# A change to a kernel

A Trainium2 kernel in Tile for eight cores. Each change is traced through the code before it is run; then its result is given, and at the end why.

## The inputs

From the reference program:

~~~python
D_MODEL = 1024
BATCH = 1
SEQ = 512
DEPTH = 2
SB_HEADS = 4
SB_HEAD_DIM = 64
Q_BLOCK = 128
RET_HEADS = 4
RET_QK_DIM = 64
RET_V_DIM = 128
RET_CHUNK = 128
ROPE_BASE = 10000.0
POOL_GROUPS = 4
POOL_GROUP_DIM = 64
POOL_WINDOWS = (2, 4, 8, 16)
N_BRANCHES = 3
D_FF = 2816
EPS = 1e-6
SB_W = SB_HEADS * SB_HEAD_DIM
RET_QK_W = RET_HEADS * RET_QK_DIM
RET_V_W = RET_HEADS * RET_V_DIM
POOL_W = POOL_GROUPS * POOL_GROUP_DIM
SPLITS = (SB_W, SB_W, SB_W, RET_QK_W, RET_QK_W, RET_V_W, RET_V_W, POOL_W, N_BRANCHES * D_MODEL)
D_IN = SB_W * 3 + RET_QK_W * 2 + RET_V_W * 2 + POOL_W + N_BRANCHES * D_MODEL
kernel_name = "hybrid_sb_retention_pool_macaron"
_drawn_inputs = setup_float32
def setup_float32(seed: int = 0) -> dict:
    key = jax.random.key(0)
    ks = jax.random.split(key, 20)
    def w(k, shape, fan_in):
        return jax.random.normal(k, shape, jnp.float32) * (fan_in ** -0.5)
    def gain(k, shape):
        return 1.0 + 0.02 * jax.random.normal(k, shape, jnp.float32)
    return {
        "x": jax.random.normal(ks[0], (BATCH, SEQ, D_MODEL), jnp.float32),
        "g_ffn1": gain(ks[1], (DEPTH, D_MODEL)),
        "w1_ffn1": w(ks[2], (DEPTH, D_MODEL, D_FF), D_MODEL),
        "w3_ffn1": w(ks[3], (DEPTH, D_MODEL, D_FF), D_MODEL),
        "w2_ffn1": w(ks[4], (DEPTH, D_FF, D_MODEL), D_FF),
        "g_mix": gain(ks[5], (DEPTH, D_MODEL)),
        "w_in": w(ks[6], (DEPTH, D_MODEL, D_IN), D_MODEL),
        "w_branch_sb": w(ks[7], (DEPTH, SB_W, D_MODEL), SB_W),
        "w_branch_ret": w(ks[8], (DEPTH, RET_V_W, D_MODEL), RET_V_W),
        "w_branch_pool": w(ks[9], (DEPTH, POOL_W, D_MODEL), POOL_W),
        "w_pool": w(ks[10], (DEPTH, POOL_GROUPS, POOL_GROUP_DIM, POOL_GROUP_DIM), POOL_GROUP_DIM),
        "pool_scale": gain(ks[11], (DEPTH, POOL_W)),
        "w_out": w(ks[12], (DEPTH, D_MODEL, D_MODEL), D_MODEL),
        "g_ffn2": gain(ks[13], (DEPTH, D_MODEL)),
        "w1_ffn2": w(ks[14], (DEPTH, D_MODEL, D_FF), D_MODEL),
        "w3_ffn2": w(ks[15], (DEPTH, D_MODEL, D_FF), D_MODEL),
        "w2_ffn2": w(ks[16], (DEPTH, D_FF, D_MODEL), D_FF),
        "g_final": gain(ks[17], (D_MODEL,)),
    }
def setup_float32(seed=0):
    import zlib
    import numpy as np
    out = dict(_drawn_inputs(seed))
    spreads = {}
    factors = {'g_ffn1': 4.123, 'pool_scale': 20.561, 'g_ffn2': 30.424, 'g_final': 23.808, 'g_mix': 3.659}
    for name, (base, spread) in spreads.items():
        noise = np.random.default_rng([zlib.crc32(name.encode()), seed]).standard_normal(out[name].shape)
        drawn = base * np.exp(spread * noise) if base else spread * noise
        out[name] = __import__('jax').numpy.asarray(drawn.astype(out[name].dtype))
    for name, factor in factors.items():
        out[name] = (out[name] * factor).astype(out[name].dtype)
    return out
def setup_inputs():
    return {k: jnp.asarray(v).astype(jnp.bfloat16) for k, v in setup_float32(0).items()}
~~~

## The kernel

This version passes the check below. Lines that stand in the diff are not repeated here, as marked.

~~~python
import numpy as np
import ml_dtypes
import concourse.bass as bass
from concourse import mybir
BF = mybir.dt.bfloat16
F32 = mybir.dt.float32
AF = mybir.ActivationFunctionType
OP = mybir.AluOpType
GROUPS = [list(range(8))]
MESH = ("core_a", "core_b", "hbm")
D = 1024
S = 512
L = 2
NC = 2
CH = S // NC
OT = CH // 8
NB = CH // 128
FF = 352
FT = [(0, 128), (128, 128), (256, 96)]
EPS = 1e-6
def input_shard_spec():
    return {
        "w1_ffn1": (None, None, MESH), "w3_ffn1": (None, None, MESH), "w2_ffn1": (None, MESH, None),
        "w1_ffn2": (None, None, MESH), "w3_ffn2": (None, None, MESH), "w2_ffn2": (None, MESH, None),
        "w_branch_sb": (None, None, MESH), "w_branch_ret": (None, None, MESH), "w_branch_pool": (None, None, MESH),
        "w_out": (None, MESH, None),
    }
def tables():
    half = 32
    inv = 10000.0 ** (-np.arange(half) / half)
    pos = np.arange(S)
    ang = pos[:, None] * inv[None, :]
    cos = np.concatenate([np.cos(ang), np.cos(ang)], 1).T
    sin = np.concatenate([np.sin(ang), np.sin(ang)], 1).T
    kt = np.zeros((4, 128, 2, S), np.float32)
    qt = np.zeros((8, 128, 2, NC, 128), np.float32)
    for h in range(4):
        lg = np.log(1.0 - 2.0 ** (-5.0 - h))
        dec = np.exp(pos * lg)
        kt[h, :64, 0] = 1.0
        kt[h, 64:, 0] = cos / dec / 8.0
        kt[h, 64:, 1] = sin / dec / 8.0
        for p in range(2):
            for c in range(NC):
                t = c * CH + p * 128 + np.arange(128)
                qt[2 * h + p, :64, 0, c] = 0.125
                qt[2 * h + p, 64:, 0, c] = cos[:, t] * dec[t]
                qt[2 * h + p, 64:, 1, c] = sin[:, t] * dec[t]
    msk = np.zeros((2, 128, 4, 128), np.float32)
    pool = np.zeros((8, 128, 5, 128), np.float32)
    kk, qq = np.arange(128)[:, None], np.arange(128)[None, :]
    for p in range(2):
        for j in range(2):
            dq = p * 128 + qq - (j * 128 + kk)
            msk[p, :, j] = np.where(dq > 0, 0.0, -1e30)
            msk[p, :, 2 + j] = np.where(dq >= 0, 1.0, 0.0)
        for g, win in enumerate((2, 4, 8, 16)):
            for i, (c, blk) in enumerate([(0, 0), (0, 1), (1, 1), (1, 2), (1, 3)]):
                t = c * CH + p * 128 + qq
                s = blk * 128 + kk
                cnt = np.minimum(t + 1, win)
                pool[2 * g + p, :, i] = np.where((s <= t) & (s > t - win), 1.0 / cnt, 0.0) - (s == t)
    swap = np.zeros((128, 128), np.float32)
    for i in range(32):
        swap[96 + i, 64 + i] = -1.0
        swap[64 + i, 96 + i] = 1.0
    sel = np.zeros((128, 16), np.float32)
    for i in range(128):
        sel[i, i % 16] = 1.0
    sel2 = np.zeros((128, NB, OT), np.float32)
    for i in range(128):
        for b in range(NB):
            sel2[i, b, b * 16 + i % 16] = 1.0
    tri = np.where(kk > qq, -1.0, 0.0)
    cb = np.concatenate([swap, tri, np.eye(128), sel, sel2.reshape(128, -1)], 1)
    return kt, qt, msk, pool, cb.astype(np.float32)
def kernel(tc, ins, outs):
    nc = tc.nc
    out = outs[0]
    b16 = ml_dtypes.bfloat16
    kt_np, qt_np, msk_np, pool_np, cb_np = tables()
    NCB = cb_np.shape[1]
    kt_d = nc.inline_tensor(kt_np.reshape(4, 128, 2 * S), name="kt_tab")
    qt_d = nc.inline_tensor(qt_np.reshape(8, 128, 2 * NC * 128), name="qt_tab")
    mp_np = np.concatenate([np.stack([msk_np[i % 2] for i in range(8)]), pool_np], 2)
    mp_d = nc.inline_tensor(mp_np.reshape(8, 128, 9 * 128).astype(b16), name="mp_tab")
    cb_d = nc.inline_tensor(cb_np.astype(b16), name="cb_tab")
    id_d = nc.inline_tensor(np.eye(128, dtype=np.float32), name="id_tab")
    from contextlib import ExitStack
    with ExitStack() as st:
        wp = st.enter_context(tc.sbuf_pool(name="wp", bufs=1))
# ... lines 92 to 98 stand in the diff
        nc.scalar.preload_act_table_set("natural_log_exp_and_others")
        xrow = wp.tile([NC * OT, D], BF, name="xrow")
        for c in range(NC):
            dma(out=xrow[c * OT:(c + 1) * OT, :], in_=ins["x"][0, bass.ds(c * CH + pid * OT, OT), :])
        cb = wp.tile([128, NCB], BF, name="cb")
        dma(out=cb[:], in_=cb_d[:, :])
        swap, tri, ident = cb[:, 0:128], cb[:, 128:256], cb[:, 256:384]
        sel = cb[:, 384:400]
        sel2 = cb[:, 400:400 + NB * OT].rearrange("p (b t) -> p b t", b=NB)
        gains = wp.tile([48, 128], BF, name="gains")
        for i, n in enumerate(("g_ffn1", "g_mix", "g_ffn2")):
            dma(out=gains[16 * i:16 * i + 16, :], in_=ins[n][:, :].rearrange("l (a b) -> (l a) b", b=128))
        ones = wp.tile([128, 128], BF, name="ones")
        nc.vector.memset(ones[:], 1.0)
        nones = wp.tile([128, 128], BF, name="nones")
        nc.vector.memset(nones[:], -1.0)
        epsb = wp.tile([128, 2], F32, name="epsb")
        nc.vector.memset(epsb[:, 0:1], EPS)
        nc.vector.memset(epsb[:, 1:2], 1.0)
# ... lines 118 to 188 stand in the diff
        xT = [wp.tile([128, 8, OT], F32, name=f"xT{c}") for c in range(NC)]
        Q = [wp.tile([128, 2, 128], BF, name=f"Q{c}") for c in range(NC)]
        for c in range(NC):
            nc.gpsimd.memset(Q[c][:], 0.0)
        kTs = [[wp.tile([128, CH], BF, name=f"kT{l}{c}") for c in range(NC)] for l in range(L)]
        vNs = [[[wp.tile([128, 256], BF, name=f"vN{l}{c}{b}") for b in range(NB)] for c in range(NC)] for l in range(L)]
        shared = [t[:] for t in hT + yT] + [t[:] for r in rcv for t in r]
        nsem = NC * (3 * L * NB + 3 * L + L + 1)
        cc = st.enter_context(tc.collective(replica_groups=GROUPS, shared_outs=shared, sems=nsem))
        sems = iter(cc.sems)
        def bcast(dst, src, **kw):
# ... lines 200 to 252 stand in the diff
        def by_block(t):
# ... lines 254 to 274 stand in the diff
            h = hT[c]
# ... lines 276 to 296 stand in the diff
            r2 = sp.tile([128, CH], F32, name="r2", bufs=1)
            nc.vector.tensor_tensor(r1[:], kp[:, 0, :], ktab[:, 0, t0], OP.mult)
            nc.vector.tensor_tensor(r2[:], kp[:, 1, :], ktab[:, 1, t0], OP.mult)
            nc.vector.tensor_tensor(kT[:], r1[:], r2[:], OP.add)
            q1 = sp.tile([128, 128], F32, name="q1", bufs=1)
            q2 = sp.tile([128, 128], F32, name="q2", bufs=1)
            nc.vector.tensor_tensor(q1[:], qg[:, 0, :], qtab[:, 0, c, :], OP.mult)
            nc.vector.tensor_tensor(q2[:], qg[:, 2, :], qtab[:, 1, c, :], OP.mult)
            nc.vector.tensor_tensor(Q[c][0:64, 0, :], q1[0:64], q2[0:64], OP.add)
            nc.vector.tensor_tensor(Q[c][64:128, 1, :], q1[64:128], q2[64:128], OP.add)
# ... lines 307 to 404 stand in the diff
            yps = []
# ... lines 406 to 414 stand in the diff
            nc.vector.tensor_tensor(sm[:], acc[:, 0:1], acc[:, 1:2], OP.add)
            nc.scalar.activation(sm[:], sm[:], AF.Ln, scale=1.0 / D, bias=eps1[:OT])
            nc.scalar.activation(sm[:], sm[:], AF.Exp, scale=-0.5)
            o = sp.tile([OT, D], BF, name="o", bufs=1)
            for n in range(2):
                sl = slice(n * 512, (n + 1) * 512)
                nc.vector.scalar_tensor_tensor(o[:, sl], yps[n][:OT, :], sm[:], gfin[:, sl], OP.mult, OP.mult)
            na = 128 // OT
            fin = hT[c][:].rearrange("p r k t -> p r (k t)")
            bcast(fin, o[:], repeat="R t (a f) -> S (a t) R f", sizes={"a": na})
# ... lines 425 to 446 stand in the diff
~~~

## The check

Each version is built for the chip and then run in the instruction-level simulator with its race detector on. The run must end, and the outputs must be finite and agree with the reference within bounds. A version can fail by a data race, a semaphore race, a deadlock, NaN or inf, wrong values, a read of memory that it has not written, or a refusal by the build. The simulator fills memory that was never written with NaN and refuses most reads of bytes that still belong to an earlier tile. Tile gives a tile its slot at its first write; tiles of one tag take their slots in the order in which the code first writes them, while other ready work may be reordered; a deadlock over slots is found when the kernel is built.

## Change 1, to the kernel above

~~~diff
--- before.py
+++ after.py
@@ -92,7 +92,8 @@
         sp = st.enter_context(tc.sbuf_pool(name="sp", bufs=2))
         ps = st.enter_context(tc.psum_pool(name="ps", bufs=1))
         pid = nc.sync.partition_id()
-        hh = nc.sync.snap(pid // 2)
+        pida = nc.scalar.partition_id()
+        ha = nc.scalar.snap(pida // 2)
         pidv = nc.vector.partition_id()
         parv = nc.vector.snap(pidv % 2)
         dma = nc.sync.dma_start
@@ -118,71 +119,70 @@
         eps1 = epsb[:, 0:1]
         one1 = epsb[:, 1:2]
         W = [dict() for _ in range(L)]
+        adma = nc.scalar.dma_start
+        def ffn_tiles(l, f):
+            W[l][f"f{f}"] = (wp.tile([128, 8, FF], BF, name=f"w1_{l}{f}"), wp.tile([128, 8, FF], BF, name=f"w3_{l}{f}"),
+                             wp.tile([128, 3, D], BF, name=f"w2_{l}{f}"))
         def load_ffn(l, f):
-            w1 = wp.tile([128, 8, FF], BF, name=f"w1_{l}{f}")
-            w3 = wp.tile([128, 8, FF], BF, name=f"w3_{l}{f}")
-            w2 = wp.tile([128, 3, D], BF, name=f"w2_{l}{f}")
-            for t, n in ((w1, "w1"), (w3, "w3")):
-                src = ins[f"{n}_ffn{f}"][l].rearrange("(k p) n -> p k n", p=128)
-                for k0 in (0, 4):
-                    dma(out=t[:, k0:k0 + 4, :], in_=src[:, k0:k0 + 4, :])
+            w1, w3, w2 = W[l][f"f{f}"]
+            for k0 in (0, 4):
+                for t, n in ((w1, "w1"), (w3, "w3")):
+                    src = ins[f"{n}_ffn{f}"][l].rearrange("(k p) n -> p k n", p=128)
+                    yield 1.2, adma(out=t[:, k0:k0 + 4, :], in_=src[:, k0:k0 + 4, :])
             src = ins[f"w2_ffn{f}"][l]
-            dma(out=w2[:, 0:2, :], in_=src[0:256, :].rearrange("(k p) n -> p k n", p=128))
-            dma(out=w2[0:96, 2, :], in_=src[256:352, :])
-            W[l][f"f{f}"] = (w1, w3, w2)
-        def load_mix(l):
-            w = ins["w_in"][l].rearrange("(k p) n -> p k n", p=128)
-            wk = wp.tile([128, 8, 128], BF, name=f"wk{l}")
-            wv = wp.tile([128, 8, 256], BF, name=f"wv{l}")
-            wq = wp.tile([128, 8, 256], BF, name=f"wq{l}")
-            wg = wp.tile([128, 3, 8, 128], BF, name=f"wg{l}")
-            dma(out=wk[:, :, 0:64], in_=w[:, :, bass.ds(256 + hh * 64, 64)])
-            dma(out=wk[:, :, 64:128], in_=w[:, :, bass.ds(1024 + hh * 64, 64)])
-            dma(out=wv[:, :, 0:64], in_=w[:, :, bass.ds(512 + hh * 64, 64)])
-            dma(out=wv[:, :, 64:128], in_=w[:, :, bass.ds(2304 + hh * 64, 64)])
-            dma(out=wv[:, :, 128:256], in_=w[:, :, bass.ds(1280 + hh * 128, 128)])
-            dma(out=wq[:, :, 0:64], in_=w[:, :, bass.ds(hh * 64, 64)])
-            dma(out=wq[:, :, 64:128], in_=w[:, :, bass.ds(768 + hh * 64, 64)])
-            dma(out=wq[:, :, 128:256], in_=w[:, :, bass.ds(1792 + hh * 128, 128)])
-            for b in range(3):
-                dma(out=wg[:, b], in_=w[:, :, bass.ds(2560 + b * D + pid * 128, 128)])
-            wb = wp.tile([128, 12, 128], BF, name=f"wb{l}")
+            for k in range(2):
+                yield 0.73, adma(out=w2[:, k, :], in_=src[k * 128:(k + 1) * 128, :])
+            yield 0.73, adma(out=w2[0:96, 2, :], in_=src[256:352, :])
+        def mix_tiles(l):
+            t = (wp.tile([128, 8, 128], BF, name=f"wk{l}"), wp.tile([128, 8, 256], BF, name=f"wv{l}"),
+                 wp.tile([128, 8, 256], BF, name=f"wq{l}"), wp.tile([128, 3, 8, 128], BF, name=f"wg{l}"),
+                 wp.tile([128, 12, 128], BF, name=f"wb{l}"), wp.tile([128, D], BF, name=f"wo{l}"),
+                 wp.tile([128, 128], BF, name=f"wpl{l}"), wp.tile([128, 1], F32, name=f"psc{l}"))
+            wb, wpl = t[4], t[6]
             nc.gpsimd.memset(wb[64:128, 0:4, :], 0.0)
             nc.gpsimd.memset(wb[0:64, 8:12, :], 0.0)
-            dma(out=wb[0:64, 0:4, :], in_=ins["w_branch_sb"][l].rearrange("(h p) n -> p h n", p=64))
-            dma(out=wb[:, 4:8, :], in_=ins["w_branch_ret"][l].rearrange("(h p) n -> p h n", p=128))
-            dma(out=wb[64:128, 8:12, :], in_=ins["w_branch_pool"][l].rearrange("(h p) n -> p h n", p=64))
-            wo = wp.tile([128, D], BF, name=f"wo{l}")
-            dma(out=wo[:], in_=ins["w_out"][l])
-            wpl = wp.tile([128, 128], BF, name=f"wpl{l}")
             nc.gpsimd.memset(wpl[:], 0.0)
-            dma(out=wpl[64:128, 64:128], in_=ins["w_pool"][l, bass.ds(hh, 1)].rearrange("o c e -> (o c) e"))
+            W[l]["mix"] = t
+        def load_mix(l):
+            wk, wv, wq, wg, wb, wo, wpl, psc = W[l]["mix"]
+            w = ins["w_in"][l].rearrange("(k p) n -> p k n", p=128)
+            yield 0.73, adma(out=wk[:, :, 0:64], in_=w[:, :, bass.ds(256 + ha * 64, 64)])
+            yield 0.73, adma(out=wk[:, :, 64:128], in_=w[:, :, bass.ds(1024 + ha * 64, 64)])
+            yield 0.73, adma(out=wq[:, :, 0:64], in_=w[:, :, bass.ds(ha * 64, 64)])
+            yield 0.73, adma(out=wq[:, :, 64:128], in_=w[:, :, bass.ds(768 + ha * 64, 64)])
+            yield 1.46, adma(out=wq[:, :, 128:256], in_=w[:, :, bass.ds(1792 + ha * 128, 128)])
+            yield 0.73, adma(out=wv[:, :, 0:64], in_=w[:, :, bass.ds(512 + ha * 64, 64)])
+            yield 0.73, adma(out=wv[:, :, 64:128], in_=w[:, :, bass.ds(2304 + ha * 64, 64)])
+            yield 1.46, adma(out=wv[:, :, 128:256], in_=w[:, :, bass.ds(1280 + ha * 128, 128)])
+            if l == 0:
+                yield 0.73, adma(out=ktab[:].rearrange("p a b -> p (a b)"), in_=kt_d[bass.ds(ha, 1)].rearrange("o p f -> (o p) f"))
+                yield 0.5, adma(out=qtab[:].rearrange("p a b c -> p (a b c)"), in_=qt_d[bass.ds(pida, 1)].rearrange("o p f -> (o p) f"))
+                yield 0.9, adma(out=mp[:].rearrange("p a b -> p (a b)"), in_=mp_d[bass.ds(pida, 1)].rearrange("o p f -> (o p) f"))
+            yield 0.1, adma(out=wpl[64:128, 64:128], in_=ins["w_pool"][l, bass.ds(ha, 1)].rearrange("o c e -> (o c) e"))
             pscb = wp.tile([128, 1], BF, name=f"pscb{l}")
-            psc = wp.tile([128, 1], F32, name=f"psc{l}")
-            dma(out=pscb[64:128, :], in_=ins["pool_scale"][l, bass.ds(hh * 64, 64)].rearrange("(p o) -> p o", o=1))
+            yield 0.1, adma(out=pscb[64:128, :], in_=ins["pool_scale"][l, bass.ds(ha * 64, 64)].rearrange("(p o) -> p o", o=1))
             nc.gpsimd.tensor_copy(psc[64:128, :], pscb[64:128, :])
-            W[l]["mix"] = (wk, wv, wq, wg, wb, wo, wpl, psc)
-        load_ffn(0, 1)
+            for b in range(3):
+                yield 1.46, adma(out=wg[:, b], in_=w[:, :, bass.ds(2560 + b * D + pida * 128, 128)])
+            yield 0.4, adma(out=wb[0:64, 0:4, :], in_=ins["w_branch_sb"][l].rearrange("(h p) n -> p h n", p=64))
+            yield 0.73, adma(out=wb[:, 4:8, :], in_=ins["w_branch_ret"][l].rearrange("(h p) n -> p h n", p=128))
+            yield 0.4, adma(out=wb[64:128, 8:12, :], in_=ins["w_branch_pool"][l].rearrange("(h p) n -> p h n", p=64))
+            yield 0.73, adma(out=wo[:], in_=ins["w_out"][l])
+        def load_last():
+            yield 0.2, adma(out=identf[:], in_=id_d[:, :])
+            yield 0.2, adma(out=gfin[:], in_=ins["g_final"][:].rearrange("(o n) -> o n", o=1).broadcast_to([OT, D]))
+        for l in range(L):
+            ffn_tiles(l, 1)
+            mix_tiles(l)
+            ffn_tiles(l, 2)
         ktab = wp.tile([128, 2, S], F32, name="ktab")
         qtab = wp.tile([128, 2, NC, 128], F32, name="qtab")
         mp = wp.tile([128, 9, 128], BF, name="mp")
-        load_mix(0)
-        dma(out=ktab[:].rearrange("p a b -> p (a b)"), in_=kt_d[bass.ds(hh, 1)].rearrange("o p f -> (o p) f"))
-        dma(out=qtab[:].rearrange("p a b c -> p (a b c)"), in_=qt_d[bass.ds(pid, 1)].rearrange("o p f -> (o p) f"))
-        dma(out=mp[:].rearrange("p a b -> p (a b)"), in_=mp_d[bass.ds(pid, 1)].rearrange("o p f -> (o p) f"))
+        identf = wp.tile([128, 128], F32, name="identf")
+        gfin = wp.tile([OT, D], BF, name="gfin")
         neg, caus, band = mp[:, 0:2, :], mp[:, 2:4, :], mp[:, 4:9, :]
-        load_ffn(0, 2)
-        load_ffn(1, 1)
-        load_mix(1)
-        load_ffn(1, 2)
-        identf = wp.tile([128, 128], F32, name="identf")
-        dma(out=identf[:], in_=id_d[:, :])
-        gfin = wp.tile([OT, D], BF, name="gfin")
-        dma(out=gfin[:], in_=ins["g_final"][:].rearrange("(o n) -> o n", o=1).broadcast_to([OT, D]))
         gp = ps.tile([128, 512], F32, name="gp", tag="sm", bufs=2)
-        nc.tensor.matmul(gp[:, 0:48], gains[:], ident[0:48, 0:48], start=True, stop=True)
         gT = wp.tile([128, 6, 8], F32, name="gT")
-        nc.vector.tensor_copy(gT[:].rearrange("p a b -> p (a b)"), gp[:, 0:48])
         hT = [wp.tile([128, 8, 8, OT], BF, name=f"hT{c}") for c in range(NC)]
         rcv = [[wp.tile([128, D], BF, name=f"rcv{c}{b}") for b in range(NB)] for c in range(NC)]
         yT = [wp.tile([128, 8, 2, 128], BF, name=f"yT{c}") for c in range(NC)]
@@ -200,53 +200,80 @@
             s = next(sems)
             inc = cc.remote_dma_broadcast_einops(dst, src, remote_sem=s, **kw)
             cc.wait_inc(s, inc, acquire=[dst])
+        clock = [0.0]
+        def mm(o, lhs, rhs, start, stop):
+            n = 1
+            for d in rhs.shape[1:]:
+                n *= d
+            clock[0] += max(0.03, n / 1950.0 + 0.003)
+            nc.tensor.matmul(o, lhs, rhs, start=start, stop=stop)
+        def run(streams):
+            live = [dict(g=g, ready=r, rank=0, i=i) for i, (g, r) in enumerate(streams)]
+            last = None
+            while live:
+                now = [s for s in live if s["ready"] <= clock[0] + 1e-9]
+                if not now:
+                    clock[0] = min(s["ready"] for s in live)
+                    continue
+                s = min(now, key=lambda s: (s["rank"], s is not last, s["i"]))
+                try:
+                    d, s["rank"] = next(s["g"])
+                    s["ready"] = clock[0] + d
+                    if s["rank"] == 1:
+                        last = s
+                except StopIteration:
+                    live.remove(s)
+        HEAVY, LIGHT, FILL = 1, 0, 2
+        done = {}
+        def until(key):
+            while key not in done:
+                yield 0.1, LIGHT
         def norm_send(c, gi):
             x = xT[c]
-            sq = sp.tile([128, 8, OT], BF, name="sq")
+            sq = sp.tile([128, 8, OT], BF, name=f"sq{c}", bufs=1)
             nc.scalar.activation(sq[:], x[:], AF.Square)
-            xg = sp.tile([128, 8, OT], F32, name="xg")
+            xg = sp.tile([128, 8, OT], F32, name=f"xg{c}", bufs=1)
             nc.vector.tensor_tensor(xg[:], x[:], gT[:, gi, :].unsqueeze(2).broadcast_to([128, 8, OT]), OP.mult)
+            yield 0.7, LIGHT
             ss = ps.tile([128, 512], F32, name="ss", tag="sm", bufs=2)
             for k in range(8):
-                nc.tensor.matmul(ss[:, 0:OT], ones[:], sq[:, k, :], start=k == 0, stop=k == 7)
+                mm(ss[:, 0:OT], ones[:], sq[:, k, :], k == 0, k == 7)
             lg = sp.tile([128, OT], F32, name="lg")
             nc.scalar.activation(lg[:], ss[:, 0:OT], AF.Ln, scale=1.0 / D, bias=eps1)
             rs = sp.tile([128, OT], F32, name="rs")
             nc.scalar.activation(rs[:], lg[:], AF.Exp, scale=-0.5)
-            hs = sp.tile([128, 8, OT], BF, name="hs")
+            hs = sp.tile([128, 8, OT], BF, name=f"hs{c}", bufs=1)
             nc.vector.tensor_tensor(hs[:], xg[:], rs[:].unsqueeze(1).broadcast_to([128, 8, OT]), OP.mult)
             bcast(hT[c][:], hs[:], repeat="R p k t -> S p R k t")
+            yield 3.2, HEAVY
         def start(c):
             xp = ps.tile([128, 512], F32, name="xp", tag="sm", bufs=2)
             xv = xp[:, 0:8 * OT].rearrange("p (k t) -> p k t", k=8)
             for k in range(8):
-                nc.tensor.matmul(xv[:, k, :], xrow[:, k * 128:(k + 1) * 128], ident[0:NC * OT, c * OT:(c + 1) * OT], start=True, stop=True)
+                mm(xv[:, k, :], xrow[:, k * 128:(k + 1) * 128], ident[0:NC * OT, c * OT:(c + 1) * OT], True, True)
             nc.vector.tensor_copy(xT[c][:], xv)
-            norm_send(c, 0)
+            yield from norm_send(c, 0)
         def reduce_norm(c, gi):
             rp = ps.tile([128, 512], F32, name="rp", tag="sm", bufs=2)
             rv = rp[:, 0:8 * OT].rearrange("p (k t) -> p k t", k=8)
             for b in range(NB):
                 for k in range(8):
-                    nc.tensor.matmul(rv[:, k, b * 16:b * 16 + 16], rcv[c][b][:, k * 128:(k + 1) * 128], sel, start=True, stop=True)
+                    mm(rv[:, k, b * 16:b * 16 + 16], rcv[c][b][:, k * 128:(k + 1) * 128], sel, True, True)
             nc.vector.tensor_tensor(xT[c][:], xT[c][:], rv, OP.add)
-            norm_send(c, gi)
-        def sigmoid(src, n, name, parts=128):
-            e = sp.tile([128, n], F32, name=name + "e", tag="sge%d" % n)
-            nc.scalar.activation(e[:parts], src, AF.Exp, scale=-1.0)
-            nc.scalar.activation(e[:parts], e[:parts], AF.Ln, bias=one1[:parts])
-            nc.scalar.activation(e[:parts], e[:parts], AF.Exp, scale=-1.0)
-            return e
+            yield from norm_send(c, gi)
+        def sigmoid(e, src):
+            nc.scalar.activation(e, src, AF.Exp, scale=-1.0)
+            nc.scalar.activation(e, e, AF.Ln, bias=one1[:e.shape[0]])
+            nc.scalar.activation(e, e, AF.Exp, scale=-1.0)
         def send_partial(c, b, lhs, w, ks):
             snd = sp.tile([128, D], BF, name="snd", bufs=2)
-            for n in range(2):
-                yp = ps.tile([128, 512], F32, name="yp", tag="mm", bufs=4)
-                for i, (lt, rt) in enumerate(zip(lhs, w)):
-                    nc.tensor.matmul(yp[:], lt, rt[:, n * 512:(n + 1) * 512], start=i == 0, stop=i == ks - 1)
-                if n == 0:
-                    nc.scalar.activation(snd[:, 0:512], yp[:], AF.Copy)
-                else:
-                    nc.vector.tensor_copy(snd[:, 512:1024], yp[:])
+            yps = [ps.tile([128, 512], F32, name="yp", tag="mm", bufs=4) for n in range(2)]
+            for part in ((range(ks - 1), [ks - 1]) if ks > 1 else ([0],)):
+                for n in range(2):
+                    for i in part:
+                        mm(yps[n][:], lhs[i], w[i][:, n * 512:(n + 1) * 512], i == 0, i == ks - 1)
+            nc.scalar.activation(snd[:, 0:512], yps[0][:], AF.Copy)
+            nc.vector.tensor_copy(snd[:, 512:1024], yps[1][:])
             bcast(rcv[c][b][:], snd[:], rearrange="R (S t) f -> S (R t) f", sizes={"t": 16})
         def own_order(t):
             return t.rearrange("p (r b t) -> p r b t", b=NB, t=16)
@@ -254,21 +281,31 @@
             return t.rearrange("p b (r t) -> p r b t", t=16)
         def ffn(l, f, c):
             w1, w3, w2 = W[l][f"f{f}"]
-            u = sp.tile([128, 3, NB, 128], BF, name="u")
+            u = sp.tile([128, 3, NB, 128], BF, name=f"u{c}", bufs=1)
+            pend = None
+            def tail(j, m, a, s, ab):
+                nc.vector.scalar_tensor_tensor(a[:m], a[:m], 0.5, s[:m], OP.mult, OP.mult)
+                nc.vector.tensor_tensor(by_block(u[:m, j]), own_order(a[:m]), own_order(ab[:m, 1, :]), OP.mult)
             for j, (o, m) in enumerate(FT):
                 ab = ps.tile([128, 2, CH], F32, name="ab", tag="mm", bufs=4)
+                a = sp.tile([128, CH], F32, name=f"a{c}")
+                s = sp.tile([128, CH], F32, name=f"s{c}")
                 for i, w in enumerate((w1, w3)):
                     for k in range(8):
-                        nc.tensor.matmul(ab[:m, i, :].rearrange("p (r t) -> p r t", t=OT), w[:, k, o:o + m], hT[c][:, :, k, :], start=k == 0, stop=k == 7)
-                a = sp.tile([128, CH], F32, name="a")
-                nc.vector.tensor_scalar(a[:m], ab[:m, 0, :], -40.0, None, OP.max)
-                s = sigmoid(a[:m], CH, "ff", m)
-                t = a
-                nc.vector.scalar_tensor_tensor(t[:m], a[:m], 0.5, s[:m], OP.mult, OP.mult)
-                nc.vector.tensor_tensor(by_block(u[:m, j]), own_order(t[:m]), own_order(ab[:m, 1, :]), OP.mult)
+                        mm(ab[:m, i, :].rearrange("p (r t) -> p r t", t=OT), w[:, k, o:o + m], hT[c][:, :, k, :], k == 0, k == 7)
+                    if i == 0:
+                        nc.vector.tensor_scalar(a[:m], ab[:m, 0, :], -40.0, None, OP.max)
+                        sigmoid(s[:m], a[:m])
+                        if pend:
+                            tail(*pend)
+                        yield 0, HEAVY
+                pend = (j, m, a, s, ab)
+                yield (0.4 if j == 2 else 0), HEAVY
+            tail(*pend)
             for b in range(NB):
                 send_partial(c, b, [u[:m, j, b, :] for j, (o, m) in enumerate(FT)],
                              [w2[:m, j, :] for j, (o, m) in enumerate(FT)], 3)
+                yield (0 if b == 0 else 2.3), (HEAVY if b == 0 else LIGHT)
         def mix_a(l, c):
             wk, wv, wq, wg, wb, wo, wpl, psc = W[l]["mix"]
             nkb = NB * (c + 1)
@@ -276,21 +313,24 @@
             hc = sp.tile([128, 8, NB, 128], BF, name="hc", bufs=1)
             for b in range(NB):
                 nc.vector.tensor_copy(hc[:, :, b, :].rearrange("p k (r t) -> p r k t", t=OT), h[:, 4 * b:4 * b + 4, :, :])
+            kp = ps.tile([128, 2, CH], F32, name="kp", tag="mm", bufs=4)
+            for k in range(8):
+                mm(kp[:, 0, :].rearrange("p (r t) -> p r t", t=OT), wk[:, k, :], h[:, :, k, :], k == 0, k == 7)
+            kraw = sp.tile([128, CH], BF, name="kraw", bufs=1)
+            nc.scalar.activation(kraw[:], kp[:, 0, :], AF.Copy)
             myh = sp.tile([128, 8, 128], BF, name="myh", bufs=1)
             nc.vector.tensor_copy(myh[:], hc[:, :, bass.ds(parv, 1), :].rearrange("p k o t -> p k (o t)"))
-            kp = ps.tile([128, 2, CH], F32, name="kp", tag="mm", bufs=4)
-            for k in range(8):
-                nc.tensor.matmul(kp[:, 0, :].rearrange("p (r t) -> p r t", t=OT), wk[:, k, :], h[:, :, k, :], start=k == 0, stop=k == 7)
-            kraw = sp.tile([128, CH], BF, name="kraw", bufs=1)
-            nc.scalar.activation(kraw[:], kp[:, 0, :], AF.Copy)
             qg = ps.tile([128, 4, 128], F32, name="qg", tag="mm", bufs=4)
             for i in range(2):
                 for k in range(8):
-                    nc.tensor.matmul(qg[:, i, :], wq[:, k, i * 128:(i + 1) * 128], myh[:, k, :], start=k == 0, stop=k == 7)
-            qraw = sp.tile([128, 128], BF, name="qraw", bufs=1)
-            nc.scalar.activation(qraw[:], qg[:, 0, :], AF.Copy)
-            nc.tensor.matmul(kp[:, 1, :], swap, kraw[:], start=True, stop=True)
-            nc.tensor.matmul(qg[:, 2, :], swap, qraw[:], start=True, stop=True)
+                    mm(qg[:, i, :], wq[:, k, i * 128:(i + 1) * 128], myh[:, k, :], k == 0, k == 7)
+                if i == 0:
+                    qraw = sp.tile([128, 128], BF, name="qraw", bufs=1)
+                    nc.scalar.activation(qraw[:], qg[:, 0, :], AF.Copy)
+            gm = sp.tile([128, 128], F32, name=f"gm{c}", bufs=1)
+            nc.vector.tensor_scalar(gm[:], qg[:, 1, :], -40.0, None, OP.max)
+            mm(kp[:, 1, :], swap, kraw[:], True, True)
+            mm(qg[:, 2, :], swap, qraw[:], True, True)
             kT = kTs[l][c]
             t0 = slice(c * CH, (c + 1) * CH)
             r1 = sp.tile([128, CH], F32, name="r1", bufs=1)
@@ -307,98 +347,106 @@
             vp = ps.tile([128, NB, 256], F32, name="vp", tag="mm", bufs=4)
             for b in range(NB):
                 for k in range(8):
-                    nc.tensor.matmul(vp[:, b, :], hc[:, k, b, :], wv[:, k, :], start=k == 0, stop=k == 7)
-                if b == 0:
-                    nc.scalar.activation(vNs[l][c][b][:], vp[:, b, :], AF.Copy)
-                else:
-                    nc.vector.tensor_copy(vNs[l][c][b][:], vp[:, b, :])
+                    mm(vp[:, b, :], hc[:, k, b, :], wv[:, k, :], k == 0, k == 7)
+                nc.scalar.activation(vNs[l][c][b][:], vp[:, b, :], AF.Copy)
+            yield 0, LIGHT
+            if c:
+                yield from until(("z", l, c - 1))
             kTa = [kTs[l][j // NB][:, (j % NB) * 128:(j % NB) * 128 + 128] for j in range(nkb)]
             vN = [vNs[l][j // NB][j % NB] for j in range(nkb)]
             zz = ps.tile([128, 4, 2, 128], F32, name="zz", tag="at", bufs=1)
             for j in range(nkb):
                 d = j - (nkb - 2)
-                nc.tensor.matmul(zz[:, j].rearrange("p a b -> p (a b)"), kTa[j], Q[c][:].rearrange("p a b -> p (a b)"), start=True, stop=d < 0)
+                mm(zz[:, j].rearrange("p a b -> p (a b)"), kTa[j], Q[c][:].rearrange("p a b -> p (a b)"), True, d < 0)
                 if d >= 0:
-                    nc.tensor.matmul(zz[:, j, 0, :], ident, neg[:, d, :], start=False, stop=True)
+                    mm(zz[:, j, 0, :], ident, neg[:, d, :], False, True)
             z = zz[:, 0:nkb, 0, :]
             e = sp.tile([128, 4, 128], F32, name="e", bufs=1)
             ev = e[:, 0:nkb, :]
             nc.scalar.activation(ev, z, AF.Abs)
             nc.scalar.activation(ev, ev, AF.Exp, scale=-1.0)
             nc.scalar.activation(ev, ev, AF.Ln, bias=one1)
+            pr = sp.tile([128, 4, 128], BF, name="pr", bufs=1)
+            if nkb > 2:
+                nc.vector.tensor_copy(pr[:, 0:nkb - 2, :], zz[:, 0:nkb - 2, 1, :])
+            nc.vector.tensor_tensor(pr[:, nkb - 2:nkb, :], zz[:, nkb - 2:nkb, 1, :], caus, OP.mult)
+            yield 0.9, LIGHT
+            if c:
+                yield from until(("att", l, c - 1))
+            yp = ps.tile([128, 4, 128], F32, name="yq", tag="sm", bufs=2)
+            for j in range(nkb):
+                mm(yp[:, 1, :], vN[j][:, 128:256], pr[:, j, :], j == 0, j == nkb - 1)
+            ys = sp.tile([128, 2, 128], BF, name="ys")
+            pb = [(0, 0), (1, 1)] if c == 0 else [(2, 1), (3, 2), (4, 3)]
+            for i, (t, j) in enumerate(pb):
+                mm(yp[:, 2, :], vN[j][:, 0:128], band[:, t, :], i == 0, i == len(pb) - 1)
             spl = sp.tile([128, 4, 128], BF, name="spl", bufs=1)
             nc.vector.scalar_tensor_tensor(spl[:, 0:nkb, :], z, 0.0, ev, OP.max, OP.add)
             lb = sp.tile([128, 4, 128], F32, name="lb", bufs=1)
             nc.vector.scalar_tensor_tensor(lb[:, 0:nkb, :], z, 0.0, ev, OP.min, OP.subtract)
-            pr = sp.tile([128, 4, 128], BF, name="pr", bufs=1)
-            if nkb > 2:
-                nc.scalar.activation(pr[:, 0:nkb - 2, :], zz[:, 0:nkb - 2, 1, :], AF.Copy)
-            nc.vector.tensor_tensor(pr[:, nkb - 2:nkb, :], zz[:, nkb - 2:nkb, 1, :], caus, OP.mult)
-            af = ps.tile([128, 4, 128], F32, name="af", tag="sm", bufs=2)
-            for j in range(nkb):
-                for i in range(j, nkb):
-                    nc.tensor.matmul(af[:, j, :], tri if i == j else nones[:], spl[:, i, :], start=i == j, stop=i == nkb - 1)
-            nc.vector.tensor_tensor(lb[:, 0:nkb, :], lb[:, 0:nkb, :], af[:, 0:nkb, :], OP.add)
-            wt = sp.tile([128, 4, 128], BF, name="wt", bufs=1)
-            nc.scalar.activation(wt[:, 0:nkb, :], lb[:, 0:nkb, :], AF.Exp)
-            yp = ps.tile([128, 4, 128], F32, name="yq", tag="sm", bufs=2)
-            for j in range(nkb):
-                nc.tensor.matmul(yp[:, 1, :], vN[j][:, 128:256], pr[:, j, :], start=j == 0, stop=j == nkb - 1)
-            ys = sp.tile([128, 2, 128], BF, name="ys")
-            pb = [(0, 0), (1, 1)] if c == 0 else [(2, 1), (3, 2), (4, 3)]
-            for i, (t, j) in enumerate(pb):
-                nc.tensor.matmul(yp[:, 2, :], vN[j][:, 0:128], band[:, t, :], start=i == 0, stop=i == len(pb) - 1)
+            done["z", l, c] = 1
             pd = sp.tile([128, 128], BF, name="pd", bufs=1)
             nc.vector.tensor_copy(pd[:], yp[:, 2, :])
             y2 = sp.tile([128, 128], BF, name="y2", bufs=1)
             nc.scalar.activation(y2[:], yp[:, 1, :], AF.Square)
+            sg = sp.tile([128, 128], F32, name="sg", bufs=1)
+            sigmoid(sg[:], gm[:])
+            yield 0.8, LIGHT
+            af = ps.tile([128, 4, 128], F32, name="af", tag="sm", bufs=2)
+            for j in range(nkb):
+                for i in range(j, nkb):
+                    mm(af[:, j, :], tri if i == j else nones[:], spl[:, i, :], i == j, i == nkb - 1)
+            nc.vector.tensor_tensor(lb[:, 0:nkb, :], lb[:, 0:nkb, :], af[:, 0:nkb, :], OP.add)
+            wt = sp.tile([128, 4, 128], BF, name="wt", bufs=1)
+            nc.scalar.activation(wt[:, 0:nkb, :], lb[:, 0:nkb, :], AF.Exp)
             yp2 = ps.tile([128, 4, 128], F32, name="yq2", tag="sm", bufs=2)
-            nc.tensor.matmul(yp2[:, 0, :], ones[:], y2[:], start=True, stop=True)
-            nc.tensor.matmul(yp2[:, 1, :], wpl[:], pd[:], start=True, stop=True)
-            gm = sp.tile([128, 128], F32, name="gm")
-            nc.vector.tensor_scalar(gm[:], qg[:, 1, :], -40.0, None, OP.max)
-            sg = sigmoid(gm[:], 128, "gg")
+            mm(yp2[:, 0, :], ones[:], y2[:], True, True)
+            mm(yp2[:, 1, :], wpl[:], pd[:], True, True)
             nc.vector.tensor_tensor(gm[:], gm[:], sg[:], OP.mult)
-            lr = sp.tile([128, 128], F32, name="lr")
+            lr = sp.tile([128, 128], F32, name="lr", bufs=1)
             nc.scalar.activation(lr[:], yp2[:, 0, :], AF.Ln, scale=1.0 / 128, bias=eps1)
             nc.scalar.activation(lr[:], lr[:], AF.Exp, scale=-0.5)
+            nc.scalar.activation(ys[64:128, 1, :], yp2[64:128, 1, :], AF.Copy, scale=psc[64:128, :])
             nc.vector.tensor_tensor(gm[:], gm[:], lr[:], OP.mult)
             nc.vector.tensor_tensor(ys[:, 0, :], gm[:], yp[:, 1, :], OP.mult)
+            yield 1.0, LIGHT
             for j in range(nkb):
-                nc.tensor.matmul(yp[:, 0, :], vN[j][:, 0:128], wt[:, j, :], start=j == 0, stop=j == nkb - 1)
+                mm(yp[:, 0, :], vN[j][:, 0:128], wt[:, j, :], j == 0, j == nkb - 1)
             nc.vector.tensor_copy(ys[0:64, 1, :], yp[0:64, 0, :])
-            nc.scalar.activation(ys[64:128, 1, :], yp2[64:128, 1, :], AF.Copy, scale=psc[64:128, :])
+            done["att", l, c] = 1
             bcast(yT[c][:], ys[:], repeat="R p a t -> S p R a t")
+            yield 2.5, HEAVY
+        gates = {}
         def mix_gates(l, c):
             wg = W[l]["mix"][3]
-            gs = []
             for b in range(3):
                 g = ps.tile([128, 2, CH], F32, name="gt", tag="mm", bufs=4)
                 for k in range(8):
-                    nc.tensor.matmul(g[:, 0, :].rearrange("p (r t) -> p r t", t=OT), wg[:, b, k, :], hT[c][:, :, k, :], start=k == 0, stop=k == 7)
-                gc = sp.tile([128, CH], F32, name=f"gs{b}")
+                    mm(g[:, 0, :].rearrange("p (r t) -> p r t", t=OT), wg[:, b, k, :], hT[c][:, :, k, :], k == 0, k == 7)
+                gc = sp.tile([128, CH], F32, name=f"gs{c}{b}", bufs=1)
                 nc.vector.tensor_scalar(gc[:], g[:, 0, :], -40.0, None, OP.max)
-                nc.scalar.activation(gc[:], gc[:], AF.Exp, scale=-1.0)
-                nc.scalar.activation(gc[:], gc[:], AF.Ln, bias=one1)
-                nc.scalar.activation(gc[:], gc[:], AF.Exp, scale=-1.0)
-                gs.append(gc)
-            return gs
-        def mix_b(l, c, gs):
+                sigmoid(gc[:], gc[:])
+                gates[l, c, b] = gc
+                yield 0, FILL
+        def mix_b(l, c):
             wk, wv, wq, wg, wb, wo, wpl, psc = W[l]["mix"]
             m = []
             for b in range(3):
                 bp = ps.tile([128, 2, CH], F32, name="bp", tag="mm", bufs=4)
                 for h in range(4):
                     rhs = yT[c][:, 2 * h:2 * h + 2, 0 if b == 1 else 1, :]
-                    nc.tensor.matmul(bp[:, 0, :].rearrange("p (r t) -> p r t", r=2), wb[:, 4 * b + h, :], rhs, start=h == 0, stop=h == 3)
-                t = gs[b]
-                nc.vector.tensor_tensor(t[:], gs[b][:], bp[:, 0, :], OP.mult)
+                    mm(bp[:, 0, :].rearrange("p (r t) -> p r t", r=2), wb[:, 4 * b + h, :], rhs, h == 0, h == 3)
+                t = gates[l, c, b]
+                nc.vector.tensor_tensor(t[:], t[:], bp[:, 0, :], OP.mult)
                 m.append(t)
-            nc.vector.tensor_tensor(m[0][:], m[0][:], m[1][:], OP.add)
-            mg = sp.tile([128, NB, 128], BF, name="mg")
+                if b == 1:
+                    nc.vector.tensor_tensor(m[0][:], m[0][:], m[1][:], OP.add)
+            mg = sp.tile([128, NB, 128], BF, name="mg", bufs=1)
             nc.vector.tensor_tensor(by_block(mg[:]), own_order(m[0][:]), own_order(m[2][:]), OP.add)
+            yield 0.6, HEAVY
             for b in range(NB):
                 send_partial(c, b, [mg[:, b, :]], [wo[:]], 1)
+            yield 2.3, LIGHT
         def finish(c):
             acc = sp.tile([OT, 2], F32, name="acc")
             junk = sp.tile([OT, 512], BF, name="junk", bufs=1)
@@ -406,9 +454,9 @@
             for n in range(2):
                 yp = ps.tile([128, 512], F32, name="fy", tag="mm", bufs=4)
                 for b in range(NB):
-                    nc.tensor.matmul(yp[:OT, :], sel2[:, b, :], rcv[c][b][:, n * 512:(n + 1) * 512], start=b == 0, stop=False)
+                    mm(yp[:OT, :], sel2[:, b, :], rcv[c][b][:, n * 512:(n + 1) * 512], b == 0, False)
                 for k in range(4):
-                    nc.tensor.matmul(yp[:OT, k * 128:(k + 1) * 128], xT[c][:, 4 * n + k, :], identf[:], start=False, stop=k == 3)
+                    mm(yp[:OT, k * 128:(k + 1) * 128], xT[c][:, 4 * n + k, :], identf[:], False, k == 3)
                 nc.scalar.activation(junk[:], yp[:OT, :], AF.Square, accum_out=acc[:, n:n + 1])
                 yps.append(yp)
             sm = sp.tile([OT, 1], F32, name="sm1")
@@ -425,22 +473,53 @@
             dst = out[0, c * CH:(c + 1) * CH, :].rearrange("(r t) (a f) -> a t r f", t=OT, a=na)
             for a in range(na):
                 dma(out=dst[a], in_=fin[a * OT:(a + 1) * OT])
-        for c in range(NC):
-            start(c)
-        for l in range(L):
-            for c in range(NC):
-                ffn(l, 1, c)
-                reduce_norm(c, 2 + l)
-            gs = {}
-            for c in range(NC):
-                mix_a(l, c)
-                gs[c] = mix_gates(l, c)
-            for c in range(NC):
-                mix_b(l, c, gs[c])
-                reduce_norm(c, 4 + l)
-            for c in range(NC):
-                ffn(l, 2, c)
+        def chunk(c):
+            for l in range(L):
+                yield from ffn(l, 1, c)
+                yield from reduce_norm(c, 2 + l)
+                fill = mix_gates(l, c)
+                run_later.append(fill)
+                yield from mix_a(l, c)
+                for _ in fill:
+                    yield 0, HEAVY
+                yield from mix_b(l, c)
+                yield from reduce_norm(c, 4 + l)
+                yield from ffn(l, 2, c)
                 if l + 1 < L:
-                    reduce_norm(c, l + 1)
+                    yield from reduce_norm(c, l + 1)
                 else:
                     finish(c)
+        run_later = []
+        def filler():
+            while len(over) < NC:
+                for f in list(run_later):
+                    r = next(f, None)
+                    if r is None:
+                        run_later.remove(f)
+                        continue
+                    yield r
+                    break
+                else:
+                    yield 0.3, FILL
+        over = []
+        def whole(c):
+            yield from chunk(c)
+            over.append(c)
+        def loader():
+            for d, _ in load_ffn(0, 1):
+                pass
+            yield 8.0, LIGHT
+            for g, pace in ((load_mix(0), 1.2), (load_ffn(0, 2), 1.8), (load_ffn(1, 1), 2.2), (load_mix(1), 2.2), (load_ffn(1, 2), 2.2), (load_last(), 2.0)):
+                for d, _ in g:
+                    yield d * pace, LIGHT
+        E = mybir.EngineType
+        with tc.manual_schedule(engines={E.PE, E.Activation, E.DVE, E.Pool}):
+            ld = loader()
+            next(ld)
+            nc.tensor.matmul(gp[:, 0:48], gains[:], ident[0:48, 0:48], start=True, stop=True)
+            nc.vector.tensor_copy(gT[:].rearrange("p a b -> p (a b)"), gp[:, 0:48])
+            for c in range(NC):
+                for _ in start(c):
+                    pass
+            clock[0] = 0.0
+            run([(whole(0), 0.0), (whole(1), 2.0), (filler(), 0.0), (ld, 0.0)])
~~~

### Trace

1. The diff in order.
- Prologue: `hh` on sync becomes `ha`, `pida` on scalar.
- Loads: tiles are made up front, and generators issue the DMAs from `nc.scalar`.
- Scheduling: `mm` keeps a model clock, `run` picks among streams, and `done` carries two flags.
- `norm_send`, `ffn`: per-chunk tags `sq{c}`, `xg{c}`, `hs{c}`, `u{c}`, `a{c}`, `s{c}`, and a deferred `tail`.
- `send_partial`: two `yp` banks are interleaved.
- `mix_a`: `gm` is read early, PSUM tag `sm` is reordered, and yields are added.
- Gates: generators, with tag `gs{c}{b}` at one buffer.
- Driver: two chunks, a filler and a loader under `manual_schedule`.

2. Names and operands. All DMAs with `ha` or `pida` go through `adma = nc.scalar.dma_start`, so the registers live on the issuing engine. ACT-issued plain copies are HWDGE. `hh` has no printed use left. `sigmoid(s[:m], a[:m])` slices `one1` to 96 for the last block. `psc` is copied on Pool from `pscb` in SBUF. No operand is illegal.

3. Does SBUF still fit? In bytes per partition:
- FFN weights 4×17408 = 69632; mix weights 2×21760 + 128 = 43648.
- Other `wp`: xrow 2048, cb 928, gains/ones/nones 768, epsb 32, ktab 4096, qtab 2048, mp 2304, identf 512, gfin 2048, gT 192, hT 8192, rcv 8192, yT 8192, xT 2048, Q 1024, kT 2048, vN 4096. The `wp` total is 162048.
- `sp`: sq/xg/hs 4096, lg/rs 512, u 3072, a 4096, s 4096, snd 4096, hc 4096, myh 2048, kraw/qraw 768, gm 1024, r1/r2 2048, q1/q2 1024, e 2048, pr 1024, ys 1024, spl 1024, lb 2048, pd/y2 512, sg 512, wt 1024, lr 512, gs 6144, mg 512, acc/sm 128, junk 1024, o 2048. The `sp` total is 50560.

The sum is 212608. The Trainium skill's SBUF page gives about 208 KiB usable, about 212,800 bytes. It fits by about 200 bytes: narrow, but inside.

4. PSUM tag `mm`, four banks. What stays held over a yield? In `ffn`, `tail(*pend)` precedes the yield after `i == 0`, so one `ab` is held per chunk at any yield. Inside a step a chunk reaches two. `mix_a` consumes `kp`, `qg` and `vp` before `yield 0, LIGHT`; `qg` is no longer kept, because `gm` is taken early. `gt`, `bp` and `yps` are consumed before their yields. Peak: two `ab` in one chunk and one in the other, then a filler bank only at a yield. A slot always comes free from earlier instructions.

5. PSUM tag `sm`, two banks. The order is now `yp`, `af`, `yp2`, with `yp` kept to the end. `af` is read by the `lb` add before `yp2` is written, so `yp2` can take `af`'s slot from the free pool. Across yields only `yp` stays. Chunk 1 allocates its own after `until(("att", l, c - 1))`, which is set after the last read of chunk 0's `yp`. `rp` and `ss` each finish within a step.

6. Tag `at`, one buffer. Chunk 1 writes `zz` after `done["z", l, 0]`, set after `lb`, the last reader. `e` and `pr` of chunk 0 are also read by then; `spl`, `lb`, `wt`, `sg`, `pd`, `y2`, `lr` are rewritten only after `att`. Chunk 0 of layer 1 has no guard against chunk 1 of layer 0, but two FFNs and several 3.2 waits lie between, and chunk 1's steps there are LIGHT, so they go first.

7. `mg` has one buffer and is read after `yield 0.6, HEAVY`. Could chunk 1 write it between? Chunk 0's `mix_b` runs 2.5 or more after `att`; chunk 1 must still take 0.8, 1.0 and then 2.5, which does not rule it out. Even if chunk 1 slipped in, its DVE write would wait for PE matmuls that need only the earlier `mg` and banks freed by earlier DVE reads. No cycle follows.

8. Are weights issued before their readers? A late DMA in program order would leave its reader memory that is not written. `next(ld)` issues all of `load_ffn(0, 1)`. The later `run` starts `ld` at 0, so the 8.0 is dropped. By hand, chunk 0 takes FFN steps ending at 1.07 and 2.14; chunk 1 then becomes `last` and runs six steps to 8.6. Loader steps fall after each: `wk`, `wq` by 6.4, `wv` by 10.7, `ktab` 12.9, `qtab` 14.5, `mp` 16, `wpl` 17.7, `pscb` about 19.7, `wg` 19.9 to 23.8. The first `mix_a` is chunk 1 at about 23.9. It uses `wk`, `wq`, `wv`, the tables, all issued. `wb` and `wo` come by about 36; `mix_b` is at about 42.

9. The later loads. `load_ffn(0, 2)` starts at about 37 and issues `w3`'s second half near 45, `w2` by 50; the FFN starts near 54. `load_ffn(1, 1)` has `w1` and `w3` near 62 against a start near 77. `load_mix(1)` starts near 69, has `wv` near 90 and the last `wg` near 100; the layer 1 mix starts near 100 with a long step before any gate, and `wo` comes near 108 against `mix_b` after 110. `load_ffn(1, 2)` has `w1`, `w3` by about 118 against 124; `load_last` comes before `finish`. The margins are positive in this rough count, the thinnest being `wg` and `wb` of layer 1.

10. Gates. `for _ in fill` drains what the filler left, so `gates[l, c, b]` exists for all three before `mix_b`. An exhausted generator gives None and is removed; the filler ends when `over` holds two.

11. Accumulation. `send_partial` keeps its two open groups in separate tiles, so `first_mm` on one does not clear the other; the Trainium skill's PSUM page makes that clearing per bank and quadrant. In `yp`, groups 1, 2 and 0 close one after another. `ab` halves follow one another, with the DVE read of half 0 tracked against the PE writes to the same bank.

12. Remote writes. Could a peer overwrite `hT[c]` while a late gate reads it? A peer's next `norm_send` needs this core's partial, made from `mg`, which needs all three gates. `rcv` and `yT` are chained the same way through `reduce_norm` and `mix_b`. Semaphores drawn: per chunk 6 norm sends, 2 `ys`, 12 partials, 1 final, which is 21; `nsem` is 2×(12+6+2+1) = 42. Every core traces the same order, so draws match.

13. Arithmetic. `tail` gives 0.5·a·s times the second product, as before. `gm` times `sg` times `lr` is unchanged; `ys[64:128, 1]` only moves earlier.

14. Weighing. No fault is certain. The riskiest new accesses are likely the first reads of layer 1's `wg` and `wb` against the paced loader; the LIGHT rank in `yield d * pace, LIGHT` issues a load ahead of HEAVY steps only once it is ready, so the order rests on the pacing. The narrow space margin is next. The forecast is a pass.

Verdict before the run: it passes the check (chance of passing: 76 in 100).

### Result

The version passed the check.

## Why change 1 passed

A near version deadlocked:

~~~text
concourse.bass_interp.DeadlockException: Deadlock detected!
Tile zz_719 (needed by I-720, InstMatmult from kernel.py::209) is waiting for a slot of tag 'at' of pool 'ps' (bufs=1); all of that tag's slots are held by zz_708.
If the tiles on a line above must be live at the same time, raise bufs= for their tag or give some of them another tag.
Core 0, ins I-721, InstMatmult from kernel.py::209 deadlocked waiting for instruction I-720, InstMatmult from kernel.py::209 to start in instruction I-721
Core 0, ins I-722, InstMatmult from kernel.py::209 deadlocked waiting for instruction I-720, InstMatmult from kernel.py::209 to start in instruction I-722
[cut]
~~~

From that version to this one:

~~~diff
--- before.py
+++ after.py
@@ -350,8 +350,7 @@
                     mm(vp[:, b, :], hc[:, k, b, :], wv[:, k, :], k == 0, k == 7)
                 nc.scalar.activation(vNs[l][c][b][:], vp[:, b, :], AF.Copy)
-            done["kv", l, c] = 1
             yield 0, LIGHT
             if c:
-                yield from until(("kv", l, c - 1))
+                yield from until(("z", l, c - 1))
             kTa = [kTs[l][j // NB][:, (j % NB) * 128:(j % NB) * 128 + 128] for j in range(nkb)]
             vN = [vNs[l][j // NB][j % NB] for j in range(nkb)]
@@ -373,4 +372,6 @@
             nc.vector.tensor_tensor(pr[:, nkb - 2:nkb, :], zz[:, nkb - 2:nkb, 1, :], caus, OP.mult)
             yield 0.9, LIGHT
+            if c:
+                yield from until(("att", l, c - 1))
             yp = ps.tile([128, 4, 128], F32, name="yq", tag="sm", bufs=2)
             for j in range(nkb):
@@ -384,4 +385,5 @@
             lb = sp.tile([128, 4, 128], F32, name="lb", bufs=1)
             nc.vector.scalar_tensor_tensor(lb[:, 0:nkb, :], z, 0.0, ev, OP.min, OP.subtract)
+            done["z", l, c] = 1
             pd = sp.tile([128, 128], BF, name="pd", bufs=1)
             nc.vector.tensor_copy(pd[:], yp[:, 2, :])
@@ -412,4 +414,5 @@
                 mm(yp[:, 0, :], vN[j][:, 0:128], wt[:, j, :], j == 0, j == nkb - 1)
             nc.vector.tensor_copy(ys[0:64, 1, :], yp[0:64, 0, :])
+            done["att", l, c] = 1
             bcast(yT[c][:], ys[:], repeat="R p a t -> S p R a t")
             yield 2.5, HEAVY
~~~

The easiest break was `zz`: one PSUM slot (`tag="at", bufs=1`), while `mix_a` yields 0.9 in the middle of using it. After that yield a chunk still reads `z`, in the `spl` and `lb` instructions. Two lines keep this right: `done["z", l, c] = 1` stands after `lb`, the last reader, and chunk 1 stops at `yield from until(("z", l, c - 1))` before its first write of `zz`. So all readers of chunk 0's tile are already in program order.

The near version waited on `"kv"`, set before `zz` was even written. Chunk 1 could then write `zz` during chunk 0's pause. The message fits this: `zz_719`, needed by I-720, waits for the slot of tag `at`, "held by zz_708". That these are chunk 1 and chunk 0 is likely. The likely cycle is that chunk 1's `pr` instruction on the Vector engine waits for I-720, and chunk 0's `spl` and `lb`, which release the slot, are queued behind it under `manual_schedule`.

The deciding rule comes from the message: with `bufs=1` the second tile waits for the first to be released. The kernel before the change traced all of `mix_a(l, 0)` before `mix_a(l, 1)`, so nothing came between.

On a chip. No chip run of this version is shown, and a pass in the simulator leaves that open.

The trace in hindsight. The forecast was right. Step 6 decided it: "set after `lb`, the last reader" is the line the near version lacked. The 212608 bytes against about 208 KiB, the 42 semaphores and the 23.9 start of the first `mix_a` recount. Steps 8 and 9 rest on the model clock, and step 9's times are rough estimates; the pass settles that no weight was read before it was loaded and that SBUF space suffices. Step 6's unguarded case, chunk 0 of layer 1 against chunk 1 of layer 0, rests on pacing, and this run met no deadlock there. Step 7's "even if chunk 1 slipped in" does come about by the model clock in layer 0, and the run met no deadlock there.

To carry over. When chunks are interleaved by generators under a manual schedule, check each single-buffer tile still live at a yield: if its remaining readers would be queued behind an instruction that waits for the other chunk's write of that tag, set the flag that lets the other chunk write after the tile's last reader, not after an earlier phase, or raise `bufs=` or give the chunks tags of their own.
